# A change to a kernel

A Trainium2 kernel in raw Bass. Each change is traced through the code before it is run; then its result is given, and at the end why.

## The inputs

From the reference program:

~~~python
D_MODEL = 1024
BATCH = 1
SEQ = 256
DEPTH = 2
MIX_WIDTH = D_MODEL
SSD_HEADS = 8
SSD_HEAD_DIM = 64
SSD_INNER = SSD_HEADS * SSD_HEAD_DIM
SSD_GROUPS = 2
SSD_STATE = 128
SSD_CONV = 4
SSD_CHUNK = 256
SSD_XBC = SSD_INNER + 2 * SSD_GROUPS * SSD_STATE
SC_HEADS = 4
SC_HEAD_DIM = 64
SC_WIDTH = SC_HEADS * SC_HEAD_DIM
SC_CONV = 3
NSA_HEADS = 4
NSA_HEAD_DIM = 64
NSA_WIDTH = NSA_HEADS * NSA_HEAD_DIM
NSA_KV = NSA_HEAD_DIM
CMP_BLOCK = 32
CMP_STRIDE = 16
CMP_HIDDEN = 128
SEL_BLOCK = 64
SEL_TOPK = 16
SEL_LOCAL = 2
WINDOW = 512
Q_BLOCK = 128
ROPE_THETA = 10000.0
D_FF = 2752
FFN_CONV = 3
EPS = 1e-6
NEG = -1e30
FORCE = 1e9
IN_SIZES = (SSD_INNER, SSD_XBC, SSD_HEADS, SC_WIDTH, SC_WIDTH, SC_WIDTH, NSA_WIDTH,
            NSA_KV, NSA_KV, NSA_KV, NSA_KV, NSA_KV, NSA_KV, 3 * NSA_HEADS)
N_IN = sum(IN_SIZES)
GRID_W = 64
CTX_LEN = 256
N_MIXERS = 4
N_MOD = 9
D_FF_2 = 2816
ROPE_BASE = 10000.0
ROPE_DIM = 64
NEG_INF = -1e30
MLA_HEADS = 8
MLA_Q_RANK = 512
MLA_NOPE = 128
def setup_inputs(seed=0):
    out = dict(first_inputs(seed))
    for name, value in second_inputs(seed + 1).items():
        if name != "x":
            out[name + "_2"] = value
    return out
def setup_inputs(seed=0):
    import zlib
    import numpy as np
    out = dict(_drawn_inputs(seed))
    spreads = {}
    factors = {'ssd_d': 5.875,
     'ssd_norm_w': 3.509,
     'cmp_k_pos': 8.0,
     'cmp_v_pos': 8.0,
     'ffn_norm_w': 3.17,
     'ffn_conv_b': 3.16,
     'final_norm_w': 2.776,
     'mod_b_2': 2.872,
     'norm_g_2': 8.0,
     'final_norm_g_2': 2.802,
     'mla_q_norm_2': 8.0,
     'mla_kv_norm_2': 8.0,
     'swa_sink_2': 8.0}
    for name, (base, spread) in spreads.items():
        noise = np.random.default_rng([zlib.crc32(name.encode()), seed]).standard_normal(out[name].shape)
        drawn = base * np.exp(spread * noise) if base else spread * noise
        out[name] = jnp.asarray(drawn.astype(out[name].dtype))
    for name, factor in factors.items():
        out[name] = (out[name] * factor).astype(out[name].dtype)
    return out
~~~

## The kernel

This version passes the check below. Parts that the changes do not touch are left out, as marked.

~~~python
from contextlib import ExitStack
import concourse.bass as bass
import numpy as np
from concourse import mybir
F32 = mybir.dt.float32
F32R = mybir.dt.float32r
ALU = mybir.AluOpType
ACT = mybir.ActivationFunctionType
AXX = mybir.AxisListType.X
P = 128
DM = 1024
KD = DM // P
# ... lines 13 to 22 left out
CMP_BLOCK, CMP_STRIDE, N_CMP = 32, 16, 15
# ... lines 24 to 33 left out
HALF_FF = 11
DOWN = HALF_FF * P
# ... lines 36 to 44 left out
def ffn_stages(name):
    return [(name + "_up0", HALF_FF, PANEL), (name + "_down0", KD, DOWN),
            (name + "_up1", HALF_FF, PANEL), (name + "_down1", KD, DOWN)]
STAGES += ffn_stages("m0a") + [("mla_down", 4, PANEL), ("mla_o", 4, PANEL)] + ffn_stages("m0b") + ffn_stages("m1a")
STAGES += [("swa_qkv", 7, PANEL), ("swa_o", 4, PANEL), ("m1b_up", FF2_TILES, PANEL), ("m1b_down", 2 * KD, DOWN)]
WIDTH = {name: width for name, _, width in STAGES}
IN_ORDER = (0, 1, 3, 7, 8, 9, 10, 11, 12, 5, 6, 4)
IN_PANELS = len(IN_ORDER)
MIXED = (6, 4, 5, 0, 1, 2, 3, 7)
PAIR_W = 1536
MLA_OUT_BEGUN = 4
SWA_OUT_BEGUN = 3
DOWN_ORDER, PAIR_ORDER = (2, 0, 1, 3), (1, 0)
FIRST = {"mla_down": DOWN_ORDER[0:2]}
SPLIT_AT = {}
for _name, _count, _ in STAGES:
    _order = IN_ORDER if _name.endswith("_in") else DOWN_ORDER if _name == "mla_down" else range(_count)
    _split = [(_name, _n) for _n in _order]
    if _name == "mla_down":
        _split += [(f"mla_pair{_p}", _n) for _p in range(4) for _n in PAIR_ORDER]
    for _at in _split:
        SPLIT_AT[_at] = len(SPLIT_AT)
# ... lines 67 to 75 stand in the diff
        _take = 2 if "_up" in _name else 1
# ... lines 77 to 83 stand in the diff
    WHOLE_AFTER[f"l{_l}_in", IN_ORDER[6]] = [(f"l{_l}_cmp", n) for n in range(2)]
STREAM = ([(name, count, width, True) for name, count, width in STAGES] + [("mod", MOD_PANELS, KD * MODW, False)]
          + [(f"l{l}_cmp", 2, PANEL, False) for l in range(LAYERS)] + [(f"mla_pair{p}", 2, PAIR_W, False) for p in range(4)])
FRONT = tuple(k * TM + T - TM for k in range(2, KD + 1, 2))
FRONT = tuple(zip((0,) + FRONT[:-1], FRONT))
FRONT_HALVES = ((0, FRONT[1][1]), (FRONT[1][1], FRONT[3][1]))
def panel_width(name, n):
    return FRONT[-1][1] if name.endswith("_in") and n == 0 else WIDTH[name]
def raws_of(name, n):
    return [(name, 1), (name, 2)] if name.endswith("_in") and n == 1 else [(name, n)]
_mods = {SPLIT_AT[at] + 2: chunks for at, chunks in MOD_STEPS.items()}
ORDER, RAW_AT = [], {}
for (_name, _n), _k in SPLIT_AT.items():
    ORDER += [(n, j, KD * P if n.endswith("_in") and j == 1 else panel_width(n, j)) for n, j in raws_of(_name, _n)]
    ORDER += [(n, j, PANEL) for n, j in WHOLE_AFTER.get((_name, _n), ())]
    ORDER += [("mod", g, DM) for g in _mods.get(_k, ())]
for _k, (_name, _n, _) in enumerate(ORDER):
    RAW_AT[_name, _n] = _k
def whole_norm(tiles, a=0, b=T):
# ... lines 103 to 112 left out
PARAMS, PARAM_W = table(
# ... lines 114 to 117 left out
    + [("final1", KD), ("cond", KD * 2), ("mod_norm", LAYERS * 3 * KD), ("mod_b", LAYERS * N_MOD * KD),
       ("final2", KD), ("q_norm", 4), ("kv_norm", 2), ("sink", SWA_HEADS)])
CONSTS, CONST_W = table([("ident", P), ("tri", 2 * T), ("rot", P), ("cos1", T), ("sin1", T), ("cos2", T), ("sin2", T),
# ... lines 121 to 145 left out
def landed_part(name, n, x):
    first, blocks = half_used(name, n)
    if blocks:
        return x[:, 0:PANEL].rearrange("p (t k c) -> p t k c", t=2, k=KD)[:, :, :, 0:64]
    return x[:, 0:KD * P if first else panel_width(name, n)]
def split_part(name, n, x):
    first, blocks = half_used(name, n)
# ... lines 153 to 155 left out
    return x[:, 0:KD * P if first else panel_width(name, n)]
# ... lines 157 to 165 left out
def two_blocks(nc, xT, ctxT, params_d, consts_d, weights, out_d):
    ctx = ExitStack()
    with ctx:
# ... lines 169 to 177 left out
        def S(name):
            if name not in sems:
                sems[name] = ctx.enter_context(nc.semaphore(name))
            return sems[name]
# ... lines 182 to 200 left out
        f_pair = sb("f_pair", [P, 2, HALF_FF * 512], F32R, at=M)
# ... lines 202 to 208 left out
        cond = sb("cond", [P, 2, DM])
# ... lines 210 to 219 left out
        A = bytes_at[0]
# ... lines 221 to 235 left out
        cond_diag = sb("cond_diag", [P, 2, 512], at=A + 4096)
# ... lines 237 to 252 left out
        def par(name, a=0, b=None):
            at, w = PARAMS[name]
            return params[:, at + a:at + (w if b is None else b)]
# ... lines 256 to 262 left out
        ident = con("ident")
# ... lines 264 to 338 left out
        def _(sp):
# ... lines 340 to 342 left out
            for k, (name, n, width) in enumerate(ORDER):
                if (name, n) == ("l0_in", IN_ORDER[3]):
                    sp.dma_start(params[:, KD:PARAM_W], params_d[:, KD:PARAM_W]).then_inc(S("params_in"), 16)
                if (name, n) == ("l0_in", IN_ORDER[4]):
                    sp.dma_start(consts[:, P:CONST_W], consts_d[:, P:CONST_W]).then_inc(S("consts_in"), 16)
                if (name, n) == ("l0_out", 0):
# ... lines 349 to 379 left out
        def _(pe):
# ... lines 381 to 434 left out
            def spread_rstd(i):
                pe.wait_ge(S("rstd_ready"), i + 1)
                for b in range(2):
                    last = mm(rstd_spread[:, b * P:(b + 1) * P], rstd[:, b:b + 1].to_broadcast([P, P]), ident, True, True)
# ... lines 439 to 543 left out
            def down_by_stream(name, mid_base):
# ... lines 545 to 547 left out
                def tile(m, w, k, at, s=0):
                    return mm3(part_bank(m, s)[:, at], cols(w, k * P), both(f, slice(None), k, at), k == 0, k == HALF_FF - 1)
                ws = []
                for m in range(KD):
# ... lines 552 to 554 left out
                    for k in range(HALF_FF):
                        if m == 0 and k in (0, HALF_FF - 1):
                            pe.wait_ge(S("ff_mid"), mid_base + HALF_FF - (0 if k else 1))
                        last = tile(m, ws[m], k, slice(0, 2 * T if m < KD - 2 else T))
                    last.then_inc(S("panels_used" if m < KD - 2 else "part_done"), 1)
                for m in (KD - 2, KD - 1):
                    if m == KD - 1:
                        pe.wait_ge(S("res_done"), b + KD - 1)
                    for k in range(HALF_FF):
# ... lines 564 to 583 left out
            def down(name, N, mid_base):
# ... lines 585 to 588 left out
                for n in range(KD * per):
# ... lines 590 to 593 left out
                    for k in range(HALF_FF):
                        if n < per and k in (0, HALF_FF - 2, HALF_FF - 1):
                            pe.wait_ge(S("ff_mid"), mid_base + part * HALF_FF + (k + 1 if k else HALF_FF - 2))
                        at, edges = part * HALF_FF + k, (part == 0 and k == 0, part == per - 1 and k == HALF_FF - 1)
# ... lines 598 to 602 left out
            def up(name, count, N, sem, ready=None, first=0):
                b = take(sem, count)
                h = h_of(N)
                for n in range(first, count):
# ... lines 607 to 665 left out
            def ffn2_wide(name, sums, order=(0, 1), sums_at=4):
                first_panels(name + "_up0", order, stream_input(order), sums, sums_at)
                b = up(name + "_up0", HALF_FF, 2 * T, "ff_mid", first=2)
                down(name + "_down0", 2 * T, b)
                b = up(name + "_up1", HALF_FF, 2 * T, "ff_mid")
                return down_by_stream(name + "_down1", b)
            def mixers(l):
# ... lines 673 to 699 left out
                slot = half_slot(L + "_in", IN_ORDER[1])
                pe.wait_ge(S("high"), SPLIT_AT[L + "_in", IN_ORDER[1]] + 1)
                for t in range(2):
# ... lines 703 to 707 left out
                    if t == 0:
# ... lines 709 to 712 left out
                        panel(L + "_in", IN_ORDER[1])
# ... lines 714 to 717 left out
                def spread_condition(i):
                    if l == 0:
                        pe.wait_ge(S("cond_diag"), 4 * i + 4)
                        if i == 0:
                            pe.wait_ge(S("rstd_kept"), 1)
                        else:
                            pe.wait_ge(S("cond_act"), i)
                        mm(bank[7][:, :], inv[1024][:, :], cond_diag[:, i % 2, :], True, True).then_inc(S("cond_spread"), 1)
# ... lines 726 to 731 left out
                def in_steps(a, b):
                    for i in range(a, b):
                        j, t, k = i // 16, i // 8 % 2, i % 8
                        if t == k == 0:
                            held[0] = panel(L + "_in", IN_ORDER[j])
# ... lines 737 to 743 left out
                if l == 0:
                    pe.wait_ge(S("ident_in"), 16)
# ... lines 746 to 804 left out
                mm(bank[6][:, 160:160 + N_CMP], par(f"k_w2{l}"), hid[:, 0, :], True, True)
                mm(bank[6][0:N_CMP, 192:256], hid[:, 1, :], par(f"v_w2{l}"), True, True).then_inc(S("cmp_kv"), 1)
# ... lines 807 to 812 left out
                for tb in range(2):
                    for t in range(4):
                        last = nc.tensor.transpose(bank[4 + tb][:, t * P:(t + 1) * P], xc[:, t, tb * P:(tb + 1) * P], ident)
# ... lines 816 to 822 left out
                def spread(t):
# ... lines 824 to 829 left out
                    for h2, at in enumerate((0, 32)):
                        one = ident[at:at + HEADS, at + 2 * t + h2:at + 2 * t + h2 + 1].to_broadcast([HEADS, P])
# ... lines 832 to 843 left out
                def flips(u):
# ... lines 845 to 853 left out
                    for h2 in range(2):
                        pe.wait_ge(S("nsa_probs"), 2 * (n0 + u) + h2 + 1)
                        nc.tensor.transpose(bank[6 + u % 2][0:N_CMP, (1 + h2) * P:(2 + h2) * P], nPC[:, u % 2, h2, 0:N_CMP], ident)
                        for c in range(2 * b + 2):
                            last = nc.tensor.transpose(bank[4 + h2][:, c * P:(c + 1) * P],
                                                       nP[:, u % 2, h2, c * P:(c + 1) * P], ident)
# ... lines 860 to 923 left out
                for b in range(2):
                    last = mm(head_rstd[:, b * P:(b + 1) * P], rstd[:, b:b + 1].to_broadcast([P, P]), ident, True, True)
# ... lines 926 to 1032 left out
            def lat_flips(u):
                W = lat_unit(u)[3]
                for h2 in range(2):
# ... lines 1036 to 1038 left out
                    for c in range(W // P):
                        last = nc.tensor.transpose(bank[4 + h2][:, c * P:(c + 1) * P],
                                                   latP[:, u % 2, h2, c * P:(c + 1) * P], ident)
# ... lines 1042 to 1151 left out
            def swa_flips(u):
                for h2 in range(2):
# ... lines 1154 to 1156 left out
                    for c in range(4):
                        last = nc.tensor.transpose(bank[4 + h2][:, c * P:(c + 1) * P],
                                                   swP[:, u % 2, h2, c * P:(c + 1) * P], ident)
# ... lines 1160 to 1195 left out
        def _(act):
            take = Tally().take
            def run(out, in_, func, **kw):
                return nc.scalar.activation(out, in_, func, **kw)
            def panel_done(name, n):
                act.wait_ge(S("panels_used"), SPLIT_AT[name, n] + 1)
            def high(name, n):
# ... lines 1203 to 1205 left out
                for at in raws_of(name, n):
                    act.wait_ge(S(f"landed{raw_slot(*at)}"), landed_value(*at))
                    last = run(split_part(*at, w_hi[half_slot(name, n)]), landed_part(*at, raw[raw_slot(*at)]), ACT.Copy)
                last.then_inc(S("high"), 1)
            def entry_high(name, n, i):
# ... lines 1211 to 1214 left out
                run(k_half(w_hi[half_slot(name, n)], i), k_half(raw[slot], i), ACT.Copy).then_inc(S("high" if i else "entry_high"), 1)
# ... lines 1216 to 1249 left out
            def second_high(i):
                part, half = divmod(i, 2)
                s = half_slot("l1_in", 1)
                if part == 0:
                    if half == 0:
                        act.wait_ge(S("panels_used"), SPLIT_AT["l1_in", 1] - 1)
                        act.wait_ge(S(f"landed{raw_slot('l1_in', 1)}"), landed_value("l1_in", 1))
                    at = slice(half * KD // 2 * P, (half + 1) * KD // 2 * P)
                    run(w_hi[s][:, at], raw[raw_slot("l1_in", 1)][:, at], ACT.Copy)
                else:
                    if half == 0:
                        act.wait_ge(S(f"landed{raw_slot('l1_in', 2)}"), landed_value("l1_in", 2))
                    ks = slice(half * KD // 2, (half + 1) * KD // 2)
                    last = run(split_part("l1_in", 2, w_hi[s])[:, :, ks, :],
                               landed_part("l1_in", 2, raw[raw_slot("l1_in", 2)])[:, :, ks, :], ACT.Copy)
                    if half:
                        last.then_inc(S("high"), 1)
            def res_square(N, layers=False):
# ... lines 1268 to 1271 left out
                def tile(k):
# ... lines 1273 to 1275 left out
                    if layers:
                        run(h_thin[0][:, k, :], res[:, k, 0:T], ACT.Identity,
                            scale=par("attn_norm1", k, k + 1)).then_inc(S("norm_high"), 1)
# ... lines 1279 to 1305 left out
            def enter(after, tools, shift, first=True, x_done=None, c_half=None):
# ... lines 1307 to 1317 left out
                if first:
# ... lines 1319 to 1321 left out
                if first:
# ... lines 1323 to 1328 left out
                if first:
# ... lines 1330 to 1333 left out
                if not first:
# ... lines 1335 to 1346 left out
            def first_input():
                slot, s = raw_slot("l0_in", 0), half_slot("l0_in", 0)
                for i in range(4):
# ... lines 1350 to 1355 left out
                    run(w_hi[s][:, at], raw[slot][:, at], ACT.Copy).then_inc(S("front_high" if i < 3 else "high"), 1)
            def down(name, N, after=None, last=True, begun=0):
                per = 2 * T // N
                tile = res_square(N, after == "l1_in") if last else take("res_done", KD)
# ... lines 1360 to 1364 left out
            def project_raw(name, after, gain, shifted=False):
# ... lines 1366 to 1368 left out
                def tile(k):
                    act.wait_ge(S("res_done"), b + k + 1)
                    run(raw_of(k, shifted)[0][:, 0:T], res[:, k, 0:T], ACT.Identity, scale=gain(k)).then_inc(S("norm_high"), 1)
# ... lines 1372 to 1387 left out
            def ffn1(l, after):
# ... lines 1389 to 1406 left out
                def mid_high(n):
                    act.wait_ge(S("product_ready"), p + n + 1)
                    run(fh[:, n, :], prod[:, n % 2 * T:(n % 2 + 1) * T], ACT.Copy).then_inc(S("mid_high"), 1)
                def tile(n, ahead):
# ... lines 1411 to 1418 left out
                    for half in range(1 if pair else 2):
                        w, c = (params[:, w0 + 8 * n + 4 * half + i:w0 + 8 * n + 4 * half + i + 1] for i in (2, 3))
                        last = run(cva[:, j, half, :], ucv[:, j, half, 2:2 + T], ACT.Identity, scale=w, bias=c)
# ... lines 1422 to 1434 left out
            def down_to_streams(name, after):
# ... lines 1436 to 1440 left out
                def tile(k):
# ... lines 1442 to 1446 left out
                    run(out[:, T:2 * T], res[:, k, 0:T], ACT.Square, scale=par("final1", k, k + 1)).then_inc(S("norm_sq"), 1)
# ... lines 1448 to 1492 left out
            def ffn2_wide(name, after, shift, **kw):
                up2(name + "_up0", HALF_FF, 2 * T, name + "_down0")
                down(name + "_down0", 2 * T, name + "_up1", last=False)
                up2(name + "_up1", HALF_FF, 2 * T, name + "_down1")
# ... lines 1497 to 1501 left out
            def mixers(l):
# ... lines 1503 to 1511 left out
                def evacuate(j):
                    n = IN_ORDER[j]
# ... lines 1514 to 1518 left out
                        panel_done(L + "_in", n)
                    if j == 0:
                        act.wait_ge(S("rstd_ready"), l + 1)
                        for tb in range(2):
                            last = run(tm[:, tb, :], bank[2 + tb][:, 0:TM], ACT.Identity, scale=rstd[:, tb:tb + 1])
                    elif j == 1:
                        last = run(U[:, U_KCVC:U_KS + 1:2, PAD:UW], src, ACT.Copy)
                    elif j in (7, 8):
                        last = run(u, u, ACT.Silu)
                    elif j in (2, 10):
                        last = run(u, src, ACT.Copy)
                    else:
                        for t in range(2):
                            p = 2 * (j - 3) + t
                            last = run(xc[:, p, :], u[:, t, :], ACT.Identity, scale=par(f"conv_w{l}", 4 * p + 3, 4 * p + 4),
                                       bias=par(f"conv_b{l}", p, p + 1))
                    last.then_inc(S("in_evac"), 1)
                def ahead(j):
                    high(*((L + "_in", IN_ORDER[j + 2]) if j + 2 < IN_PANELS else (L + "_out", j + 2 - IN_PANELS)))
# ... lines 1538 to 1543 stand in the diff
                        act.wait_ge(S("cond_spread"), i + 1)
                        for j in range(4):
                            k, s = divmod(4 * i + j, 2)
                            last = run(rows[:, s, :, k], bank[7][:, j * P:(j + 1) * P], ACT.Silu, scale=float(DM))
# ... lines 1548 to 1553 stand in the diff
                run(ea[:, :], par(f"a_log{l}"), ACT.Exp).then_inc(S("dt_exp"), 1)
# ... lines 1555 to 1563 stand in the diff
                ahead(4)
                evacuate(4)
                condition(3)
                ahead(5)
                act.wait_ge(S("raw_free"), RAW_AT[L + "_cmp", 1] + 1 + RAW)
                run(hid_parts[:, :], bank[6][:, 0:P], ACT.Copy).then_inc(S("hid_copied"), 1)
                act.wait_ge(S("hid_sum"), l + 1)
                run(hid[:, :, :], bank[6][:, P:P + 2 * N_CMP].rearrange("p (c n) -> p c n", c=2),
                    ACT.Gelu_apprx_tanh).then_inc(S("hid_ready"), 1)
                evacuate(5)
                for t in range(4):
                    silu_xbc(t)
                ahead(6)
                evacuate(6)
                silu_xbc(4)
                silu_xbc(5)
                ahead(7)
                silu_xbc(6)
                silu_xbc(7)
# ... lines 1583 to 1586 left out
                def ssd_gap(t):
# ... lines 1588 to 1590 left out
                    for h2 in range(2):
                        hh, p, src = 2 * t + h2, decays[t % 2], bank[2 + 2 * (t % 2) + h2]
                        run(p[:, h2, 0:T], src[:, 0:T], ACT.Relu, bias=acs[:, 0, hh:hh + 1], scale=-1.0)
                        last = run(p[:, h2, T:384], src[:, P:T], ACT.Relu, bias=acs[:, 1, hh:hh + 1], scale=-1.0)
                    last.then_inc(S("ssd_gap"), 1)
                def ssd_exp(t):
                    act.wait_ge(S("ssd_gap"), d + t + 1)
                    p = decays[t % 2][:, :, :]
                    run(p, p, ACT.Exp, scale=-1.0).then_inc(S("ssd_exp"), 1)
                def exps(u):
                    q, W, s = u % 2, nsa_unit(u)[3], stat[:, u % 2, :]
                    act.wait_ge(S("nsa_max"), n0 + u + 1)
                    for h2 in range(2):
                        for r in range(2):
                            p, at = nP[:, q, h2, r * W:(r + 1) * W], 3 * h2 + 1 + r
                            run(p, p, ACT.Exp, bias=s[:, 6 + at:7 + at], scale=0.125, accum_out=s[:, 12 + at:13 + at])
                    for h2 in range(2):
                        p = nPC[:, q, h2, 0:N_CMP]
                        last = run(p, p, ACT.Exp, bias=s[:, 6 + 3 * h2:7 + 3 * h2], scale=0.125)
                    last.then_inc(S("nsa_exp"), 1)
                def copies(u):
# ... lines 1612 to 1614 left out
                    for h2 in range(2):
                        act.wait_ge(S("nsa_flips"), 2 * (n0 + u) + h2 + 1)
                        run(nPT[:, h2, 0:2 * W], bank[4 + h2][:, 0:2 * W], ACT.Copy)
                    run(nPCT[0:N_CMP, :, :], bank[6 + u % 2][0:N_CMP, P:3 * P].rearrange("p (h t) -> p h t", h=2),
                        ACT.Copy).then_inc(S("nsa_turned"), 1)
                def out(u):
                    i, _, qs, _ = nsa_unit(u)
                    act.wait_ge(S("nsa_prod"), n0 + u + 1)
                    run(nsa_y[:, i, qs], bank[6 + u % 2][:, 0:P], ACT.Copy).then_inc(S("nsa_out"), 1)
                def nsa_high(i):
                    act.wait_ge(S("nsa_out"), n0 + 2 * i + 2)
                    run(h_thin[0][:, 6 + i, :], nsa_y[:, i, :], ACT.Copy).then_inc(S("mix_high"), 1)
# ... lines 1627 to 1659 left out
                panel_done(L + "_in", IN_ORDER[11])
# ... lines 1661 to 1664 left out
                for i in range(2):
                    act.wait_ge(S("sc_ready"), 2 * l + i + 1)
                    run(h_thin[0][:, 4 + i, :], sct[:, i, :], ACT.Copy).then_inc(S("mix_high"), 1)
                high_y = take("ssd_scaled", 4)
                for k in range(4):
                    act.wait_ge(S("ssd_scaled"), high_y + k + 1)
                    run(h_thin[0][:, k, :], yss[:, k, :], ACT.Copy).then_inc(S("ssd_high"), 1)
# ... lines 1672 to 1674 left out
                project_raw(L + "_out", L + "_up", lambda k: par(f"ffn_norm{l}", k, k + 1))
            act.dma_start(params[:, 0:KD], params_d[:, 0:KD]).then_inc(S("gain_in"), 16)
            act.dma_start(res[:, 2:4, 0:T], xT[:, 2:4, :]).then_inc(S("x_in1"), 16)
            act.dma_start(consts[:, 0:P], consts_d[:, 0:P]).then_inc(S("ident_in"), 16)
# ... lines 1679 to 1681 left out
            for l in range(LAYERS):
                mixers(l)
                ffn1(l, f"l{l + 1}_in" if l + 1 < LAYERS else "m0a_up0")
            ffn2_wide("m0a", "mla_down", (0, 3))
            panel_done("mla_down", 2)
            for t in range(2):
                last = run(lat[:, 4 + t, :], bank[t][:, :], ACT.Copy)
# ... lines 1689 to 1695 left out
            def latents(n, i):
# ... lines 1697 to 1699 left out
                for k in (2 * n, 2 * n + 1):
                    last = run(lat[:, k, :], bank[2 - 2 * n + k % 2][:, :], ACT.Identity, scale=par("q_norm", k, k + 1))
                last.then_inc(S("lat_evac"), 1)
                act.wait_ge(S("lat_evac"), i + 1)
                for k in (2 * n, 2 * n + 1):
                    run(lat_hi[:, k, :], lat[:, k, :], ACT.Copy).then_inc(S("q_high"), 1)
# ... lines 1706 to 1708 left out
            for k in range(2):
                act.wait_ge(S("lat_normed"), k + 1)
                run(lat_hi[:, 4 + k, :], lat[:, 4 + k, :], ACT.Copy).then_inc(S("kv_high"), 1)
# ... lines 1712 to 1715 left out
            run(key_rope, bank[2][:, :], ACT.Copy).then_inc(S("lat_evac"), 1)
# ... lines 1717 to 1720 left out
            def pair_evac(p, tiles):
                qn, qr, qrot, kn, vv = pairs[p % 2]
                dst = [kn[:, 0, :], kn[:, 1, :], vv[:, 0:2, :], vv[:, 2:4, :], qn[:, 0, :], qn[:, 1, :], qr]
                for t in tiles:
# ... lines 1725 to 1731 left out
                    run(dst[t], src, ACT.Copy).then_inc(S("pair_evac"), 1)
# ... lines 1733 to 1736 left out
            def lat_exp(u, h2):
# ... lines 1738 to 1741 left out
                run(p, p, ACT.Exp, bias=s[:, 2 + h2:3 + h2], scale=q_scale[:, 1, b:b + 1],
                    accum_out=s[:, 4 + h2:5 + h2]).then_inc(S("lat_exp"), 1)
            def lat_copy(u, h2):
# ... lines 1745 to 1748 left out
                run(latPT[:, h2, 0:W], bank[4 + h2][:, 0:W], ACT.Copy).then_inc(S("lat_turned"), 1)
# ... lines 1750 to 1752 left out
            def lat_high(u):
                p, _, q, _ = lat_unit(u)
                act.wait_ge(S("lat_prod"), u + 1)
                run(h_wide[0][:, 2 * p:2 * p + 2, q], bank[6 + u % 2][:, 0:T].rearrange("p (h t) -> p h t", h=2),
                    ACT.Copy).then_inc(S("lat_high"), 1)
# ... lines 1758 to 1782 left out
            enter("m0b_up0", tools, (0, 6), first=False)
            ffn2_wide("m0b", "m1a_up0", (1, 0))
            def swa_panel(n):
                panel_done("swa_qkv", n)
                if n < 4:
                    last = run(sq_q[:, 2 * n:2 * n + 2, :], bank[n % 2][:, :].rearrange("p (a t) -> p a t", a=2), ACT.Copy)
                elif n < 6:
                    last = run(sq_k[:, 2 * (n - 4), :], bank[2 * (n % 2)][:, :], ACT.Copy)
                else:
                    for t in range(2):
                        last = run(sq_v[:, 2 * t:2 * t + 2, :], bank[6 + t][:, :].rearrange("p (a t) -> p a t", a=2),
                                   ACT.Copy)
# ... lines 1795 to 1801 left out
            def swa_exps(u):
# ... lines 1803 to 1806 left out
                for h2 in range(2):
                    run(swP[:, u % 2, h2, :], swS[:, u % 2, h2, :], ACT.Exp, bias=s[:, 2 + h2:3 + h2], scale=0.125,
                        accum_out=s[:, 4 + h2:5 + h2])
                run(s[:, 6:8], s[:, 12:14], ACT.Exp).then_inc(S("swa_exp"), 1)
            def swa_copies(u):
                for h2 in range(2):
# ... lines 1813 to 1815 left out
                    run(swPT[:, u % 2, h2, :], bank[4 + h2][:, :], ACT.Copy).then_inc(S("swa_turned"), 1)
            def swa_high(u):
                i, _, q, _ = swa_unit(u)
                act.wait_ge(S("swa_prod"), u + 1)
                run(h_thin[0][:, i, q], bank[6 + u % 2][:, 0:P], ACT.Copy).then_inc(S("swa_high"), 1)
# ... lines 1821 to 1834 left out
        def _(dve):
# ... lines 1836 to 1861 left out
                    dve.wait_ge(S("high"), SPLIT_AT[name, n] + 1)
                    dve.wait_ge(S("raw_free"), RAW_AT[name, n] + RAW)
                s = half_slot(name, n)
                V.tensor_tensor(k_half(w_lo[s], i), k_half(raw[raw_slot(name, n)], i), k_half(w_hi[s], i).bitcast(F32),
                                ALU.subtract).then_inc(S("raw_free" if i else "entry_low"), 1)
            def mod_chunk(g):
                if g == 0:
                    dve.wait_ge(S("cond_act"), 4)
                slot = raw_slot("mod", g)
                dve.wait_ge(S(f"landed{slot}"), landed_value("mod", g))
                dve.wait_ge(S("raw_free"), RAW_AT["mod", g] + RAW)
                for s in range(2):
                    link(V.tensor_tensor_reduce(products[:, :], raw[slot][:, 0:DM], cond[:, s, :], 1.0,
                                                par("mod_b", g, g + 1), ALU.mult, ALU.add, modT[:, g, s:s + 1]))
                dve.sem_inc(S("raw_free"), 1)
            def chunks(name, n):
                if (name, n) not in IN_TWO_GOES:
                    for g in MOD_STEPS.get((name, n), ()):
                        mod_chunk(g)
            def mod_part(name, n, s):
                [g] = MOD_STEPS[name, n]
                slot = raw_slot("mod", g)
                if s == 0:
                    dve.wait_ge(S(f"landed{slot}"), landed_value("mod", g))
                else:
                    dve.wait_ge(S("raw_free"), RAW_AT["mod", g] + RAW)
                link(V.tensor_tensor_reduce(products[:, :], raw[slot][:, 0:DM], cond[:, s, :], 1.0,
                                            par("mod_b", g, g + 1), ALU.mult, ALU.add, modT[:, g, s:s + 1]))
                if s:
                    dve.sem_inc(S("raw_free"), 1)
            def sweep(name, count, body, after=None, defer=False):
                for n in range(count):
                    def ahead():
                        if n + 2 < count:
                            low(name, n + 2)
                        elif after == "l1_in":
                            front_low(after, n + 2 - count)
                        elif after and (n == count - 2 or not defer):
                            low(after, n + 2 - count)
                        if n < count - 1 or not defer:
                            chunks(name, n)
                    body(n, ahead)
            def mod_gain(l, j):
                q = (l * N_MOD + 3 * j + 1) * KD
                g = par("mod_norm", (3 * l + j) * KD, (3 * l + j + 1) * KD).unsqueeze(2).to_broadcast([P, KD, 2])
# ... lines 1907 to 1919 left out
            def raw_low(l, k):
                V.scalar_tensor_tensor(h_thin[1][:, k, :], res[:, k, 0:T], par(f"attn_norm{l}", k, k + 1),
                                       h_thin[0][:, k, :].bitcast(F32), ALU.mult, ALU.subtract).then_inc(S("norm_split"), 1)
            def first_input():
                dve.wait_ge(S("gain_in"), 16)
                for n in range(KD + 1):
                    if n < KD:
                        dve.wait_ge(S(f"x_in{n // 2}"), 16)
                        V.tensor_scalar(h_thin[0][:, n, :], res[:, n, 0:T], par("attn_norm0", n, n + 1), None,
# ... lines 1929 to 1949 left out
            def enter(after, gate_of, gain, shift, landed, first=True, x_done=None, c_half=None):
# ... lines 1951 to 1979 left out
                if first:
# ... lines 1981 to 1985 left out
                if first:
# ... lines 1987 to 2035 left out
            def down(name, N, after, gate_of=None, last=True):
                per = 2 * T // N
                def body(n, ahead):
# ... lines 2039 to 2047 left out
                    if after == "l1_in" and n % per == per - 1 and n >= per:
# ... lines 2049 to 2120 left out
            def down_to_streams(name, after):
# ... lines 2122 to 2129 left out
                def body(n, ahead):
# ... lines 2131 to 2141 left out
                    if n == 6:
                        mod_gain(0, 0)
                        link(V.tensor_tensor(first_gain[:, :], par("final1"), modT[:, gains:gains + KD, 0], ALU.mult))
# ... lines 2145 to 2162 left out
                for k in range(KD):
                    V.scalar_tensor_tensor(res[:, k, 0:T], res[:, k, 0:T], par("final1", k, k + 1), rstd[:, T:2 * T],
# ... lines 2165 to 2189 left out
            def project_raw(name, after, gain, gate_of=None, at=None):
# ... lines 2191 to 2198 left out
                def body(n, ahead):
# ... lines 2200 to 2209 left out
                    if (name, 1) in IN_TWO_GOES and 1 <= n <= 2:
                        mod_part(name, 1, n - 1)
# ... lines 2212 to 2243 left out
            def ffn2_wide(name, l, c, after, shift, **kw):
                up2(name + "_up0", HALF_FF, 2 * T, name + "_down0")
                mod_half(l, c)
                down(name + "_down0", 2 * T, name + "_up1", (l, c), last=False)
                up2(name + "_up1", HALF_FF, 2 * T, name + "_down1")
# ... lines 2249 to 2262 left out
                s = sin.unsqueeze(1).to_broadcast([P, n, T]) if n > 1 else sin.unsqueeze(1)
                link(V.tensor_tensor(r, rot, s, ALU.mult))
                x2 = work[:, 1, 0:n * T].rearrange("p (a t) -> p a t", a=n)
                link(V.tensor_tensor(x2, x, c, ALU.mult))
                V.tensor_tensor(out, r, x2, ALU.add).then_inc(S(sem), 1)
                dve.wait_ge(S(sem), take(sem, 1) + 1)
            def mixers(l):
                split_done = take("norm_split", KD) + KD
                if l == 0:
                    first_input()
                else:
                    second_input(KD - 1)
                low(f"l{l}_in", 1)
                e, scaled = take("in_evac", 10), take("in_scaled", 8)
                roots = take("rms_done", 1)
                dve.wait_ge(S("rms_done"), roots + 1)
                V.reciprocal(rstd[:, 0:2], rstd[:, 0:2]).then_inc(S("rstd_ready"), 1)
                dve.wait_ge(S("norm_split"), split_done)
# ... lines 2281 to 2292 stand in the diff
                    link(V.tensor_tensor(x.rearrange("p (b h) -> p b h", b=2), tm[:, :, 0:HEADS], b2, ALU.add))
                    V.scalar_tensor_tensor(dtw[:, 0, :], x, -1.0, x, ALU.mult, ALU.max).then_inc(S("dt_raw"), 1)
                def dt_soft():
                    dve.wait_ge(S("dt_exp"), 3 * l + 3)
                    link(V.tensor_scalar(z, ex, 2.0, None, ALU.add))
                    link(V.reciprocal(z, z))
                    link(V.tensor_tensor(z, z, ex, ALU.mult))
                    link(V.tensor_tensor(z2, z, z, ALU.mult))
                    link(V.tensor_scalar(p, z2, 1.0 / 17, None, ALU.mult))
                    for c in (15, 13, 11, 9, 7, 5, 3):
                        link(V.scalar_tensor_tensor(p, p, 1.0 / c, z2, ALU.add, ALU.mult))
                    link(V.scalar_tensor_tensor(p, p, 1.0, z, ALU.add, ALU.mult))
                    link(V.tensor_scalar(x, x, 0.0, None, ALU.max))
                    link(V.scalar_tensor_tensor(dt, p, 2.0, x, ALU.mult, ALU.add))
                    e2 = ea[:, :].unsqueeze(1).to_broadcast([P, 2, HEADS])
                    V.scalar_tensor_tensor(dtw[:, 7, :].rearrange("p (b h) -> p b h", b=2),
                                           dt.rearrange("p (b h) -> p b h", b=2), -1.0, e2, ALU.mult,
                                           ALU.mult).then_inc(S("dt_ready"), 1)
# ... lines 2311 to 2328 left out
                def keys():
                    dve.wait_ge(S("rotated"), l + 1)
                    rs, xs = turned(U[:, U_KCVC:U_KS + 1:2, PAD:UW], 2)
                    if l == 0:
                        parts = ident.rearrange("p (c j n) -> p c j n", c=2, j=2)
# ... lines 2334 to 2342 left out
                def key_tiles(rs, xs):
# ... lines 2344 to 2347 left out
                    for c, kv in enumerate((kvr, kvv)):
                        tok = kv[:, :].rearrange("p (n j) -> p j n", j=CMP_STRIDE)
                        for half in range(2):
                            i = slice(8 * half, 8 * half + 8)
                            ps = par(f"pos{l}", 16 * c, 16 * c + 16)[:, i].unsqueeze(2).to_broadcast([P, 8, N_CMP])
# ... lines 2353 to 2355 left out
                def conv(t):
                    dve.wait_ge(S("in_evac"), e + 4 + t // 2)
                    c = xc[:, t, :]
                    w = par(f"conv_w{l}", 4 * t, 4 * t + 4)
                    u = U[:, U_XBC + t, :]
                    link(V.scalar_tensor_tensor(c, u[:, 2:2 + T], w[:, 2:3], c, ALU.mult, ALU.add))
                    link(V.scalar_tensor_tensor(c, u[:, 1:1 + T], w[:, 1:2], c, ALU.mult, ALU.add))
                    V.scalar_tensor_tensor(c, u[:, 0:T], w[:, 0:1], c, ALU.mult, ALU.add).then_inc(S("xbc_conv"), 1)
                def short_conv(t):
                    cc = U[:, U_SCC + t, :]
                    w = par(f"sc_w{l}", 3 * t, 3 * t + 3)
# ... lines 2367 to 2370 left out
                    link(V.scalar_tensor_tensor(o, cc[:, 2:2 + T], w[:, 1:2], o, ALU.mult, ALU.add))
                    link(V.scalar_tensor_tensor(o, cc[:, 1:1 + T], w[:, 0:1], o, ALU.mult, ALU.add))
                def short_gate(t):
                    dve.wait_ge(S("in_scaled"), scaled + 8)
                    V.tensor_tensor(sct[:, t, :], sct[:, t, :], U[:, U_SCB + t, PAD:UW], ALU.mult).then_inc(S("sc_ready"), 1)
                def spread_in():
                    dve.wait_ge(S("rstd_spread"), l + 1)
                    V.tensor_copy(rstd_of, rstd_spread).then_inc(S("rstd_kept"), 1)
                    dve.wait_ge(S("rstd_kept"), l + 1)
                    V.tensor_tensor(rstd_squared, rstd_of, rstd_of, ALU.mult)
                def scale_in(j):
                    n = IN_ORDER[j]
                    panel_done(f"l{l}_in", n)
                    x = (rstd_squared if j == 9 else rstd_of).unsqueeze(1).to_broadcast([P, 2, T])
                    V.tensor_tensor(U[:, 2 * n - 2:2 * n, PAD:UW], in_bank(j)[:, :].rearrange("p (a t) -> p a t", a=2), x,
                                    ALU.mult).then_inc(S("in_scaled"), 1)
                def in_low(j):
                    low(f"l{l}_in", IN_ORDER[j])
                if l:
# ... lines 2390 to 2424 stand in the diff
                dve.wait_ge(S("cumulated"), cu + 1)
                V.tensor_copy(acs[:, :, :], bank[5][:, 0:16].rearrange("p (b h) -> p b h", b=2))
# ... lines 2427 to 2444 stand in the diff
                keep = con("cmp_keep").rearrange("p (b t) -> p b t", b=2)
                tri = con("tri").rearrange("p (b t) -> p b t", b=2)
                def maxes(u):
                    dve.wait_ge(S("nsa_scored"), n0 + u + 1)
                    s, q, b, W = stat[:, u % 2, :], u % 2, u % 2, nsa_unit(u)[3]
                    for h2 in range(2):
                        for r in range(2):
                            at = 3 * h2 + 1 + r
                            V.tensor_tensor_reduce(nP[:, q, h2, r * W:(r + 1) * W], bank[2 + h2][:, r * W:(r + 1) * W],
                                                   causal[:, b, 0:W], 1.0, -3e38, ALU.add, ALU.max, s[:, at:at + 1])
                    for h2 in range(2):
                        ins = V.tensor_tensor_reduce(nPC[:, q, h2, 0:N_CMP], compressed(u)[:, N_CMP * h2:N_CMP * h2 + N_CMP],
                                                     cadd[:, b, 0:N_CMP], 1.0, -3e38, ALU.add, ALU.max, s[:, 3 * h2:3 * h2 + 1])
                    link(ins)
                    V.tensor_scalar(s[:, 6:12], s[:, 0:6], -0.125, None, ALU.mult).then_inc(S("nsa_max"), 1)
                def probs(u):
                    dve.wait_ge(S("nsa_exp"), n0 + u + 1)
                    s, q, W = stat[:, u % 2, :], u % 2, nsa_unit(u)[3]
                    i, b, _, _ = nsa_unit(u)
# ... lines 2464 to 2476 left out
                            p, at = nP[:, q, h2, r * W:(r + 1) * W], 25 + 3 * h2 + r
                            ins = V.tensor_scalar(p, p, s[:, at:at + 1], None, ALU.mult)
                        ins.then_inc(S("nsa_probs"), 1)
                def decay_scores(g):
                    dve.wait_ge(S("cb_ready"), 2 * l + g + 1)
                    V.tensor_tensor(cbT[:, g, 0:T], bank[6 + g][:, 0:T], tri[:, 0, :], ALU.mult)
                    link(V.tensor_tensor(cbT[:, g, T:384], bank[6 + g][:, T:384], tri[:, 1, P:T], ALU.mult))
                def mats(t):
                    dve.wait_ge(S("ssd_exp"), d + t + 1)
                    p = decays[t % 2][:, :, :]
                    c = cbT[:, t // 2, :].unsqueeze(1).to_broadcast([P, 2, 384])
                    V.tensor_tensor(p, p, c, ALU.mult).then_inc(S("ssd_mat"), 1)
                def out(t):
                    dve.wait_ge(S("ssd_y"), d + t + 1)
                    link(V.scalar_tensor_tensor(yss[:, t, :], xc[:, t, :], par(f"d_skip{l}", t, t + 1),
                                                bank[6 + t % 2][:, 0:T], ALU.mult, ALU.add))
                    V.tensor_tensor(yss[:, t, :], yss[:, t, :], U[:, U_Z + t, PAD:UW], ALU.mult).then_inc(S("ssd_out"), 1)
                def mixed_low(n):
                    src, k = (sct[:, n, :], 4 + n) if n < 2 else (nsa_y[:, n - 2, :], 4 + n)
# ... lines 2496 to 2504 stand in the diff
                    V.tensor_tensor(xdt[:, tb, :].rearrange("p (h d) -> p h d", h=HEADS),
                                    bank[4 + tb][:, :].rearrange("p (h d) -> p h d", h=HEADS), d8,
                                    ALU.mult).then_inc(S("xdt_ready"), 1)
                decay_scores(0)
                decay_scores(1)
                if l:
                    mod_part("l1_in", IN_ORDER[7], 0)
                else:
                    probs(0)
                mats(0)
                if l:
                    mod_part("l1_in", IN_ORDER[7], 1)
                mats(1)
                in_low(10)
                out(0)
                mats(2)
                out(1)
                if l:
                    probs(0)
                mats(3)
                scale_in(9)
# ... lines 2526 to 2530 left out
                in_low(11)
# ... lines 2532 to 2536 left out
                scale_in(11)
# ... lines 2538 to 2546 left out
                for k in range(4):
                    V.scalar_tensor_tensor(yss[:, k, :], yss[:, k, :], par(f"ssd_norm{l}", k, k + 1), head_rstd,
# ... lines 2549 to 2557 left out
                project_raw(f"l{l}_out", f"l{l}_up", lambda k: par(f"ffn_norm{l}", k, k + 1), at=out_bank)
            for l in range(LAYERS):
                mixers(l)
                ffn1(l, f"l{l + 1}_in" if l + 1 < LAYERS else "m0a_up0")
            ffn2_wide("m0a", 0, 2, "mla_down", (0, 3))
            low("mla_down", 1)
            normed(2, 2 * T, lambda k: lat[:, 4 + k, :], lambda k: lat[:, 4 + k, :],
                   lambda k: par("kv_norm", k, k + 1), "lat_normed")
# ... lines 2566 to 2643 left out
            enter("m0b_up0", (0, 5), lambda k, s: mod(0, 7, k, s), (0, 6), landed, first=False)
# ... lines 2645 to 2677 left out
            def swa_max(u):
                i, b, _, _ = swa_unit(u)
                dve.wait_ge(S("swa_scored"), u + 1)
                s, sink = stat[:, u % 2, :], par("sink", 2 * i, 2 * i + 2)
# ... lines 2682 to 2717 left out
            for k in range(KD):
                V.scalar_tensor_tensor(normed_f[:, k, 0:T], res[:, k, 0:T], par("final2", k, k + 1), rstd_spread, ALU.mult,
# ... lines 2720 to 2739 left out
def constants():
# ... lines 2741 to 2746 left out
    put("ident", np.eye(P))
# ... lines 2748 to 2765 left out
    end = np.arange(16) * CMP_STRIDE + CMP_BLOCK - 1
    put("cmp_add", np.where(end <= tok, 0, NEG))
    put("cmp_keep", end <= tok)
# ... lines 2769 to 2771 left out
def kernel(**inputs):
# ... lines 2773 to 2775 left out
    par = np.zeros((P, PARAM_W), np.float32)
    def put(name, v):
        at, w = PARAMS[name]
        par[:v.shape[0], at:at + w] = v.reshape(v.shape[0], -1)
# ... lines 2780 to 2784 left out
    for name, first in MOD_FIRST.items():
        w[name] = mods[first:first + MOD_COUNT[name]]
    for l in range(LAYERS):
# ... lines 2788 to 2816 left out
        for j, s in enumerate("ab"):
# ... lines 2818 to 2823 left out
            else:
                for part in range(2):
                    w[f"m{l}{s}_up{part}"] = gv[part * HALF_FF:(part + 1) * HALF_FF]
                    w[f"m{l}{s}_down{part}"] = dn[part::2]
    put("final1", columns(a["final_norm_w"]))
    put("cond", np.stack([columns(a["c_2"][0]), columns(a["c_ctx_2"])], -1))
# ... lines 2830 to 2859 left out
    arrays = {"x": tokens(a["x"]), "ctx": tokens(a["ctx_2"]), "params": par, "consts": constants()}
# ... lines 2861 to 2870 left out
~~~

## The check

Each version is built for the chip and then run in the instruction-level simulator with its race detector on. The run must end, and the outputs must be finite and agree with the reference within bounds. A version can fail by a data race, a semaphore race, a deadlock, NaN or inf, wrong values, a read of memory that it has not written, or a refusal by the build. The simulator fills memory that was never written with NaN and refuses most reads of bytes that still belong to an earlier tile.

## Change 1, to the kernel above

~~~diff
--- before.py
+++ after.py
@@ -67,9 +67,9 @@
 WIDTH.update({f"mla_pair{_p}": PAIR_W for _p in range(4)})
 MOD_STEPS = {}
 _chunk = 0
-for _name, _steps in ([("l0_down", [*range(0, 14, 2), 13]), ("l1_in", (IN_ORDER[0], IN_ORDER[1], IN_ORDER[7])), ("l1_out", range(1, 2)),
+for _name, _steps in ([("l0_down", [*range(0, 14, 2), 13]), ("l1_in", (IN_ORDER[0], IN_ORDER[7])), ("l1_out", range(1, 2)),
                        ("l1_down", range(0, 8, 2))]
-                      + [("m0a_up0", range(HALF_FF)), ("m0a_down0", range(4)), ("m0a_up1", range(HALF_FF)),
+                      + [("m0a_up0", range(HALF_FF)), ("m0a_down0", range(5)), ("m0a_up1", range(HALF_FF)),
                          ("m0b_up0", range(HALF_FF)), ("m0b_up1", range(HALF_FF)),
                          ("m1a_up0", range(HALF_FF)), ("m1a_up1", range(7))]):
     for _n in _steps:
@@ -77,7 +77,7 @@
         MOD_STEPS[_name, _n] = range(_chunk, _chunk + _take)
         _chunk += _take
 assert _chunk == CHUNKS
-IN_TWO_GOES = {("l1_in", IN_ORDER[0]), ("l1_in", IN_ORDER[1]), ("l1_in", IN_ORDER[7]), ("l1_out", 1)}
+IN_TWO_GOES = {("l1_in", IN_ORDER[0]), ("l1_in", IN_ORDER[7]), ("l1_out", 1)}
 assert all(len(MOD_STEPS[at]) == 1 for at in IN_TWO_GOES)
 WHOLE_AFTER = {}
 for _l in range(LAYERS):
@@ -1538,6 +1538,12 @@
                 def silu_xbc(t):
                     act.wait_ge(S("xbc_conv"), x + t + 1)
                     run(xc[:, t, :], xc[:, t, :], ACT.Silu).then_inc(S("xbc_ready"), 1)
+                def conditions(first, end):
+                    for i in range(first, end if l == 0 else first):
+                        if i >= 8 and i % 4 == 0:
+                            act.wait_ge(S("cond_spread"), i // 4 - 1)
+                        run(cond_diag[:, i // 4 % 2, i % 4 * P:(i % 4 + 1) * P], ident, ACT.Copy,
+                            scale=par("cond", i, i + 1)).then_inc(S("cond_diag"), 1)
                 def condition(i):
                     if l == 0:
                         rows = cond[:, :, :].rearrange("p s (q k) -> p s q k", k=KD)
@@ -1548,6 +1554,10 @@
                         last.then_inc(S("cond_act"), 1)
                 ahead(0)
                 evacuate(0)
+                if l == 0:
+                    act.wait_ge(S("params_in"), 16)
+                    act.wait_ge(S("ident_in"), 16)
+                conditions(0, 8)
                 act.wait_ge(S("dt_raw"), l + 1)
                 run(dtw[:, 1, :], dtw[:, 0, :], ACT.Exp, scale=-1.0).then_inc(S("dt_exp"), 1)
                 run(gate[:, :, :], tm[:, :, 136:148], ACT.Exp, scale=-1.0).then_inc(S("dt_exp"), 1)
@@ -1555,9 +1565,11 @@
                 evacuate(1)
                 ahead(1)
                 condition(0)
+                conditions(8, 12)
                 evacuate(2)
                 ahead(2)
                 condition(1)
+                conditions(12, 16)
                 ahead(3)
                 evacuate(3)
                 condition(2)
@@ -2281,12 +2293,6 @@
                 V.memset(tpos[:, CMP_BLOCK * N_CMP:], 0.0)
                 link(V.memset(U[:, U_SCC:U_Z, 0:PAD], 0.0))
                 ex, x, z, z2, p, dt = (dtw[:, i, :] for i in (1, 2, 3, 4, 5, 6))
-                def conditions(first, end):
-                    for i in range(first, end):
-                        if i >= 8 and i % 4 == 0:
-                            dve.wait_ge(S("cond_spread"), i // 4 - 1)
-                        V.tensor_scalar(cond_diag[:, i // 4 % 2, i % 4 * P:(i % 4 + 1) * P], ident, par("cond", i, i + 1),
-                                        None, ALU.mult).then_inc(S("cond_diag"), 1)
                 def dt_biased():
                     dve.wait_ge(S("in_evac"), e + 1)
                     b2 = par(f"dt_bias{l}").unsqueeze(1).to_broadcast([P, 2, HEADS])
@@ -2390,35 +2396,26 @@
                     mod_part("l1_in", IN_ORDER[0], 0)
                 else:
                     dve.wait_ge(S("params_in"), 16)
-                    dve.wait_ge(S("ident_in"), 16)
-                    conditions(0, 8)
                 in_low(2)
                 dt_biased()
                 spread_in()
                 if l:
                     mod_part("l1_in", IN_ORDER[0], 1)
-                else:
-                    conditions(8, 12)
+                in_low(3)
                 dt_soft()
-                in_low(3)
-                if l:
-                    mod_part("l1_in", IN_ORDER[1], 0)
-                    mod_part("l1_in", IN_ORDER[1], 1)
-                else:
-                    conditions(12, 16)
                 turning()
                 in_low(4)
                 rs, xs = keys()
+                in_low(5)
                 scale_in(3)
-                in_low(5)
                 key_tiles(rs, xs)
+                in_low(6)
                 scale_in(4)
                 queries()
-                in_low(6)
                 conv(0)
-                conv(1)
                 scale_in(5)
                 in_low(7)
+                conv(1)
                 conv(2)
                 conv(3)
                 cu = take("cumulated", 1)
@@ -2427,18 +2424,18 @@
                 for at in (0, 32):
                     last = V.tensor_copy(acsT[at:at + HEADS, :], bank[5][at:at + HEADS, T:2 * T])
                 last.then_inc(S("acs_ready"), 1)
+                scale_in(6)
+                in_low(8)
                 conv(4)
-                scale_in(6)
                 conv(5)
-                in_low(8)
                 ck = take("cmp_kv", 1)
                 dve.wait_ge(S("cmp_kv"), ck + 1)
                 for h2, rows in enumerate(halves):
                     V.tensor_copy(kc[rows, h2, :], bank[6][rows, 160:160 + N_CMP])
                 V.tensor_copy(vc[:, :], bank[6][0:N_CMP, 192:256]).then_inc(S("kv_ready"), 1)
+                scale_in(7)
                 conv(6)
                 conv(7)
-                scale_in(7)
                 d, n0 = 4 * l, 4 * l
                 causal = con("causal").rearrange("p (b t) -> p b t", b=2)
                 cadd = con("cmp_add").rearrange("p (b t) -> p b t", b=2)
@@ -2496,9 +2493,9 @@
                     dve.wait_ge(S("mix_high"), 4 * l + (2, 3, 1, 4)[n])
                     V.tensor_tensor(h_thin[1][:, k, :], src, h_thin[0][:, k, :].bitcast(F32),
                                     ALU.subtract).then_inc(S("mixed"), 1)
-                in_low(9)
                 maxes(0)
                 scale_in(8)
+                in_low(9)
                 for tb in range(2):
                     dve.wait_ge(S("x_turned"), 2 * l + tb + 1)
                     d8 = dt.rearrange("p (b h) -> p b h", b=2)[:, tb, :].unsqueeze(2).to_broadcast([P, HEADS, 64])
~~~

### Trace

1. Hunks, in order.
- `MOD_STEPS` loses `("l1_in", IN_ORDER[1])`, and `m0a_down0` goes from 4 steps to 5. This moves `ORDER`, `RAW_AT`, the raw slots, and which `modT[:, g, :]` is made where.
- `IN_TWO_GOES` loses the same key.
- `conditions` moves from DVE to ACT as `ACT.Copy` with a `[P, 1]` scale. It writes `cond_diag` (SBUF) from `ident` and `params`, with semaphores `cond_diag` and `cond_spread`.
- ACT gains waits on `params_in` and `ident_in`, then `conditions(0, 8)`, `(8, 12)` and `(12, 16)`.
- DVE loses its `ident_in` wait, the `conditions` calls and both `mod_part("l1_in", IN_ORDER[1], ...)`.
- DVE reorders `in_low(3)`, `(5)`, `(6)`, `(8)`, `(9)`, `scale_in(6)`, `(7)` and `conv(1)`, with semaphores `high`, `raw_free` and `in_scaled`.

2. Chunk total. `mod_b` has 2*9*8 = 144 columns.
- Before: `l0_down` has steps 0,2,4,6,8,10,12,13 = 8, `l1_in` 3 (11), `l1_out` 1 (12), `l1_down` steps 0,2,4,6 = 4 (16), `m0a_up0` 22 (38), `m0a_down0` 4 (42), then 22, 22, 22, 22 and 14, giving 144.
- After: 8, 10, 11, 15, 37, 42, then the same tail to 144. The assertion `_chunk == CHUNKS` holds. `IN_TWO_GOES` names only existing keys of length 1.

3. Numbering. `MOD_STEPS[...] = range(_chunk, _chunk + _take)` gives before: `l0_down` 0..7, `l1_in` 8, 9, 10, `l1_out` 11, `l1_down` 12..15. After: `l1_in` 8, 9, `l1_out` 10, `l1_down` 11, 12, 13, 14 at n = 0, 2, 4, 6, and `("m0a_up0", 0)` holds 15 and 16. Chunk 15 has moved from layer 1 into the stage behind it. From chunk 42 onward nothing differs, so the question is who reads chunks up to 41 early.

4. Does a reader need chunk 15 before `m0a_up0`? `down_to_streams` has `if n == 6: mod_gain(0, 0)`. In `mod_gain`, `q = (l * N_MOD + 3 * j + 1) * KD` = 8 for l = j = 0, and its gain vector is KD = 8 wide, so it concerns `modT` columns 8..15. The next line reads `modT[:, gains:gains + KD, 0]` and multiplies it by `par("final1")`, a gain applied to the final norm of the first model. That places the body at the end of layer 1, on `l1_down`, before `m0a_up0`. The definition of `gains` is left out, but `q` agrees with 8.

5. Could column 15 be written by another instruction? The writers printed are `mod_chunk` and `mod_part`, both writing `modT[:, g, s:s + 1]` with g from `MOD_STEPS`. The sweep calls `chunks(name, n)` for its own stage's n only. For `l1_down` these are g = 11, 12, 13, 14 at n = 0, 2, 4, 6. g = 15 is issued by the `m0a_up0` sweep at n = 0, later on the same DVE queue. In the old code g = 15 came at `l1_down` n = 6, the step where `mod_gain(0, 0)` stands, so the deadline was met with no spare step. Now the read of `modT[:, 15, 0]` precedes its first write on every schedule. The host-side `MOD_FIRST` and `MOD_COUNT` choose the weights, but cannot create this write. Never-written SBUF holds NaN in the simulator, so the gain for k = 7 becomes NaN.

6. Would any wait block first? Raw order in layer 1: `_mods` puts the chunk of `IN_ORDER[0]` behind `in_2`, and that of `IN_ORDER[7]` behind `in_9`. DVE issues `in_low(2)`, `mod_part(.., 0)`, `mod_part(.., 1)`, `in_low(3)`: release order matches. `in_low(9)` still precedes `mod_part("l1_in", IN_ORDER[7], 0)`, then `in_low(10)`. The raw entry removed after `in_3` loses both its `ORDER` record and its `raw_free` increment, so that count closes.

7. Condition pipeline on ACT. The increments are 8, then 12, then 16. PE needs 4, 8, 12, 16 for i = 0..3. `conditions(8, 12)` first waits `cond_spread >= 1`, already met by `condition(0)`; `conditions(12, 16)` waits for 2, met by `condition(1)`. The first half of the double buffer is rewritten only after PE spread 0, the second after spread 1. PE spread 0 needs `rstd_kept >= 1`, given by DVE `spread_in`, before `in_low(3)`. `spread_in` depends on nothing after ACT's `conditions(0, 8)`. `dt_biased` needs `in_evac` e + 1, and `evacuate(0)` is ahead of the conditions. No cycle appears.

8. Operands and inputs. An ACTIVATE computes `func(scale * in + bias)` and takes a per-partition pointer scale, as the Trainium skill's "ScalarE: Activation LUTs" page states; input, scale and output are SBUF. `par("cond")` is covered by the `params_in` wait, `ident` by `ident_in`. DVE reads `ident` next in `keys()`, after `wait_ge(S("rotated"), l + 1)`; the PE signal chain behind it includes `pe.wait_ge(S("ident_in"), 16)`, and `rstd_spread` was itself made with `ident`. The dropped DVE wait is covered through PE. Which other tiles share `A + 4096` is left out.

9. Reordered lows. `in_low(3)` needs `ahead(1)`, behind the three `dt_exp` increments and `evacuate(1)`; `dt_exp` needs `dt_raw`, issued in `dt_biased` earlier. `in_low(5)` before `scale_in(3)` needs `ahead(3)`, which stands before `evacuate(3)`; `in_low(6)` needs `ahead(4)`. ACT's `condition(2)` between them needs `cond_diag` 12, already issued. `in_low(7)` needs the `cmp` panels freed, and `key_tiles` comes before it. `conv(1)` comes after it, but ACT's `silu_xbc(0)` to `(3)` stand after `ahead(5)`, so no loop. `in_low(8)` needs `ahead(6)`, after those four, and `conv(3)` is earlier on DVE.

10. `in_low(9)` after `maxes(0)` and `scale_in(8)`: `maxes(0)` waits `nsa_scored`, and PE might run panel 9 before that scoring. The PE lines for this order are left out, so it remains open and carries no finding. `scale_in(7)` before `conv(6)` needs only panel 7, whose low was issued much earlier.

11. Ranking. The certain fault is the first gain of model two: chunk 15 is first written in `m0a_up0`, while `mod_gain(0, 0)` and `first_gain` use columns 8..15 at `l1_down` n = 6. The possible stall around `in_low(9)` would come earlier in time but has no printed support. The unwritten column reads as NaN and goes through the tensor multiply into `first_gain` and the normed stream. The naming is close to a never-written read, since that is the cause; because the fill is NaN, the forecast is that NaN is what surfaces first.

Verdict before the run: it produces NaN or inf (chance of passing: 6 in 100).

### Result

The version read memory that it had not written, or went out of bounds.

~~~text
RuntimeError: Attempt to read data for sbuf tensor sb_modT_77 (id: 34) accessed memory that's partially uninitialized
~~~

## Trying a fix

Step 5 found this fault: `sb_modT_77` (id: 34) is likely its `modT`, and "partially uninitialized" fits column 15 alone missing from columns 8..15. A fifth chunk in `l1_down` by n = 6 supplies it; `m0a_down0` gives one back to keep `CHUNKS`, and `l1_in` stays relieved.

~~~diff
--- before.py
+++ after.py
@@ -69,6 +69,6 @@
 _chunk = 0
 for _name, _steps in ([("l0_down", [*range(0, 14, 2), 13]), ("l1_in", (IN_ORDER[0], IN_ORDER[7])), ("l1_out", range(1, 2)),
-                       ("l1_down", range(0, 8, 2))]
-                      + [("m0a_up0", range(HALF_FF)), ("m0a_down0", range(5)), ("m0a_up1", range(HALF_FF)),
+                       ("l1_down", (0, 2, 4, 5, 6))]
+                      + [("m0a_up0", range(HALF_FF)), ("m0a_down0", range(4)), ("m0a_up1", range(HALF_FF)),
                          ("m0b_up0", range(HALF_FF)), ("m0b_up1", range(HALF_FF)),
                          ("m1a_up0", range(HALF_FF)), ("m1a_up1", range(7))]):
~~~

`l1_down` now makes chunks 11 to 15 at n = 0, 2, 4, 5, 6, so the last lands where the passing kernel had it, and `m0a_up0` again starts at 16. The total stays 144. The new raw entry follows the release order of `low` and `chunks`, as adjacent steps 12 and 13 of `l0_down` do. What remains is a hidden fault: a wrong `ACT.Copy` scale, or a left-out line tied to raw slots. Chance of passing: 85 in 100.

The patched version passed the check.

The run confirms that no read of an unwritten `modT` column remains and that the values agree; the patched version was not run on a chip. The patch cures the fault. It gives up the fifth `m0a_down0` step and adds a step at `l1_down` n = 5, which makes chunk 14, so that n = 6 makes chunk 15. A free earlier step, such as n = 1 of `l0_down`, would also shift the count. That the chunk of n = 6 comes before the gain rests on left-out lines.

## Why change 1 failed

The deadline rule comes from the code: every `modT` column that a gain reads has to be computed earlier on the DVE queue. The refusal of the unwritten read comes from the check. Before the change the running count reached `l1_down` at 12, so its four steps ended with chunk 15 at n = 6, the step of `mod_gain(0, 0)`. No semaphore or assertion in the printed code guards that placement. On a chip the code itself would take leftover SBUF bytes as a gain, so harm follows; not run.

The trace in hindsight. The cause was right, but the stated outcome was not: the forecast expected NaN to surface, while the simulator refused the read itself. Steps 3 to 5 decided it. Step 5's "the gain for k = 7 becomes NaN" and step 11's "NaN is what surfaces first" are false: the run stopped at the uninitialized read of `modT`. So is step 11's claim that the unwritten column goes through the multiply into `first_gain` and the normed stream. Step 6 also misorders the DVE: `mod_part("l1_in", IN_ORDER[0], 0)` stands before `in_low(2)`, not after it; the release order still matches, since only the `s = 1` part increments `raw_free`. The recounts 8, 10, 11, 15, 37, 42 and 144 hold. Step 4 rested on the unprinted definition of `gains`, supported by the printed `q`. The patched version keeps the ACT `conditions` and the reordered lows, so the open doubt of step 10 about `in_low(9)` is no stall in the simulator.

To carry over. When a step is removed from a running-count schedule such as `MOD_STEPS`, recompute which chunk each later step makes and compare it with the first reader of that column; a matching total proves nothing about deadlines. An unwritten SBUF read by a DVE instruction, like this one of `modT`, is refused by this check before any NaN spreads.
